# A change to a kernel

A Trainium2 kernel in raw Bass. Each change is traced through the code before it is run; then its result is given, and at the end why.

## The inputs

From the reference program:

~~~python
D_MODEL = 2048
BATCH = 1
SEQ = 256
DEPTH = 1
HEAD_DIM = 128
N_HEADS_A = D_MODEL // (2 * HEAD_DIM)
N_KV_A = 2
N_HEADS_B = D_MODEL // (2 * HEAD_DIM)
N_KV_B = 2
N_HEADS = N_HEADS_A + N_HEADS_B
MIX_WIDTH = N_HEADS * HEAD_DIM
IDX_HEADS = 16
IDX_DIM = 64
TOPK_MAX = 256
WINDOW = 128
Q_BLOCK = 128
D_FF = 11 * D_MODEL // 4
CONV_WIDTH = 3
N_MOD = 6
EPS = 1e-6
NEG = -1e30
IN_WIDTH = (N_HEADS_A * HEAD_DIM + 2 * N_KV_A * HEAD_DIM + IDX_HEADS * IDX_DIM + IDX_DIM + IDX_HEADS
            + N_HEADS_B * HEAD_DIM + 2 * N_KV_B * HEAD_DIM)
kernel_name = "hymba_dsa_swa_sink_alibi_convffn_adaln"
_drawn_inputs = setup_inputs
def setup_inputs(seed: int = 0) -> dict:
    key = jax.random.key(seed)
    ks = jax.random.split(key, 16)
    f32 = jnp.float32
    D = D_MODEL
    nrm = lambda k, shape, s: jax.random.normal(k, shape, f32) * s
    return {
        "x": nrm(ks[0], (BATCH, SEQ, D), 1.0),
        "c": nrm(ks[1], (BATCH, D), 1.0),
        "w_ada": nrm(ks[2], (DEPTH, D, N_MOD * D), 0.5 * D ** -0.5),
        "b_ada": nrm(ks[3], (DEPTH, N_MOD * D), 0.02),
        "g_mix": 1.0 + nrm(ks[4], (DEPTH, D), 0.02),
        "w_in": nrm(ks[5], (DEPTH, D, IN_WIDTH), D ** -0.5),
        "sinks": nrm(ks[6], (DEPTH, N_HEADS_B), 1.0),
        "w_o": nrm(ks[7], (DEPTH, MIX_WIDTH, D), MIX_WIDTH ** -0.5),
        "g_ffn": 1.0 + nrm(ks[8], (DEPTH, D), 0.02),
        "w_gate": nrm(ks[9], (DEPTH, D, D_FF), D ** -0.5),
        "w_up": nrm(ks[10], (DEPTH, D, D_FF), D ** -0.5),
        "conv_w": nrm(ks[11], (DEPTH, CONV_WIDTH, D_FF), CONV_WIDTH ** -0.5),
        "conv_b": nrm(ks[12], (DEPTH, D_FF), 0.02),
        "w_down": nrm(ks[13], (DEPTH, D_FF, D), D_FF ** -0.5),
        "g_final": 1.0 + nrm(ks[14], (D,), 0.02),
    }
def setup_inputs(seed=0):
    import zlib
    import numpy as np
    out = dict(_drawn_inputs(seed))
    spreads = {}
    factors = {'g_mix': 3.582, 'sinks': 8.372, 'g_ffn': 8.0, 'conv_b': 23.875, 'g_final': 7.625}
    for name, (base, spread) in spreads.items():
        noise = np.random.default_rng([zlib.crc32(name.encode()), seed]).standard_normal(out[name].shape)
        drawn = base * np.exp(spread * noise) if base else spread * noise
        out[name] = __import__('jax').numpy.asarray(drawn.astype(out[name].dtype))
    for name, factor in factors.items():
        out[name] = (out[name] * factor).astype(out[name].dtype)
    return out
~~~

## The kernel

This version passes the check below. Parts that the changes do not touch are left out, as marked.

~~~python
from contextlib import ExitStack
import concourse.bass as bass
from concourse import mybir
ALU = mybir.AluOpType
ACT = mybir.ActivationFunctionType
AX = mybir.AxisListType
F32 = mybir.dt.float32
F32R = mybir.dt.float32r
P = 128
D = 2048
S = 256
HD = 128
KT = D // P
NB = S // P
# ... lines 15 to 20 left out
F = 11 * D // 4
FT = F // P
EPS = 1e-6
NEG = -1e30
TAKEN = -3e38
NQ = 4
QT = KT // NQ
CW = 512
CT = CW // P
RAW = 4
PAIR = 4
PASSES = F // CW
SMALL = IDXD + IDXH
IN_W = 2 * (HEADS + 2 * KV) * HD + IDXH * IDXD + SMALL
T_QA, T_KA, T_VA, T_QI, T_KI, T_QB, T_KB, T_VB = 0, 8, 10, 12, 20, 21, 29, 31
# ... lines 36 to 42 left out
SHIFT1, SCALE1, GATE1, SHIFT2, SCALE2, GATE2 = range(6)
SEG_ADA0 = ("A" * 8 + "W", 1)
# ... lines 45 to 47 left out
UNIT_KINDS = ["Q" + "A" * (1 + (u % 4 == 1)) + "W" * (u >= 6) for u in range(8)]
SEG_MID = ("".join(INDEX_KINDS) + "Q" * 4 + "".join(UNIT_KINDS) + "AWW" * 2 + "AW" * 6 + "W" * 4, 1)
SEG_UP0 = ("W" * 8, 1)
SEG_FFN_1 = ("WWWAWWWAWWWAWWWA", 1)
SEG_FFN_A = ("WWWAWWWAWWWAWWWA", 3)
SEG_FFN = ("W" * 12, 6)
SEG_LAST = ("W" * 4, 1)
SEGS = [SEG_ADA0, SEG_IN, SEG_IN3, SEG_MID, SEG_UP0, SEG_FFN_1, SEG_FFN_A, SEG_FFN, SEG_LAST]
# ... lines 56 to 61 stand in the diff
        self.kinds, self.times = SEGS[index]
        self.before = {k: sum(s.count(k) * t for s, t in SEGS[:index]) for k in "AWQ"}
        self.start = sum(len(s) * t for s, t in SEGS[:index])
    def number(self, j, i=0):
# ... lines 66 to 70 left out
    def of_kind(self, k, j, i=0):
        return self.before[k] + i * self.kinds.count(k) + self.kinds[:j + 1].count(k)
    def pair(self, j):
        return (self.of_kind("W", j) - 1) % PAIR
    def js(self, k):
        return [j for j, x in enumerate(self.kinds) if x == k]
ADA0, IN, IN3, MID, UP0, FFN_1, FFN_A, FFN, LAST = (Stream(n) for n in range(len(SEGS)))
def program(nc, x, c, w_ada, b_ada, g_mix, w_in, sinks, w_o, g_ffn, w_gate, w_up, conv_w, conv_b,
            w_down, g_final, out):
    ctx = ExitStack()
    with ctx:
        def sb(name, shape, dt=F32):
            return ctx.enter_context(nc.sbuf_tensor(name, shape, dt))
        def sem(name):
            return ctx.enter_context(nc.semaphore(name))
        x_sb = sb("x_sb", [P, NB, D])
        op_hi = sb("op_hi", [P, KT, S], F32R)
        op_lo = sb("op_lo", [P, KT, S], F32R)
        raw = sb("raw", [P, RAW, 2048])
# ... lines 90 to 97 left out
        with nc.sbuf_tensor("rows", [44, 6, P], F32) as rows:
            pass
        gate_row = sb("gate_row", [P, D])
# ... lines 101 to 103 left out
        ident = sb("ident", [P, P])
        ones = sb("ones", [P, P])
        b_rows = sb("b_rows", [24, CW])
# ... lines 107 to 111 left out
        mod_b = sb("mod_b", [P, KT])
        sink_row = sb("sink_row", [P, HEADS])
        stat = sb("stat", [P, 11])
# ... lines 115 to 146 left out
        ps = ctx.enter_context(nc.psum_tensor("ps", [P, 8, 512], F32))
# ... lines 148 to 153 left out
        w_used = sem("w_used")
# ... lines 155 to 158 left out
        const_ready = sem("const_ready")
# ... lines 160 to 164 left out
        cols_ps = sem("cols_ps")
        cols_ready = sem("cols_ready")
        sq_done = sem("sq_done")
        var_done = sem("var_done")
        root_done = sem("root_done")
        rstd_done = sem("rstd_done")
# ... lines 171 to 185 left out
        gate_ps = sem("gate_ps")
# ... lines 187 to 202 left out
        o_hi = sem("o_hi")
        o_lo = sem("o_lo")
        mix_step = sem("mix_step")
        rows2_ps = sem("rows2_ps")
# ... lines 207 to 212 stand in the diff
        silu_done = sem("silu_done")
        gu_done = sem("gu_done")
        act_hi_done = sem("act_hi_done")
        act_split = sem("act_split")
        y_added = sem("y_added")
        gate2_ps = sem("gate2_ps")
        gate2_done = sem("gate2_done")
# ... lines 220 to 226 stand in the diff
        def unit_bias(u):
            if u % 3 == 2:
                return bias
            if u % 3 == 0:
                return h32
            return xn.rearrange("p b (a k) -> p (b a) k", k=S)
        def in_chunk(q, w):
            return w_in[0, bass.ds(q * CW, CW), WIN_COL[w]:WIN_COL[w] + CW]
        def quarter(ap):
            return ap.rearrange("(k p) n -> p k n", p=P)
        def used(seg, count):
            return PAIR + count + (2 if seg in (FFN_1, FFN_A, FFN, LAST) else 0)
        UP_END = PAIR + UP0.of_kind("W", 7)
        def split(count):
            return count + RAW
        def sums(count, seg=None):
            if seg is None and GATE1_END < count <= SHIFT2_END:
                return PAIRED + GATE1_END + 2 * (count - GATE1_END)
            if seg is IN or seg is None and count <= PAIRED:
                return 2 * count
            if seg is None and count <= GATE1_END:
                return PAIRED + count
            return PAIRED + count + SHIFT2_END - GATE1_END
        PAIRED = IN3.before["A"]
# ... lines 251 to 254 left out
        def _(sp):
            segs = [ADA0, IN, IN3, MID, UP0, FFN_1, FFN_A, FFN, LAST]
            def load(seg, j, i, src, tiles=QT):
                waits = []
                if seg is not ADA0 or j >= RAW:
# ... lines 260 to 268 left out
                    for kind, count in need.items():
                        what, count = {"A": (ada_sum, sums(count, seg if seg.times > 1 else None)),
                                       "W": (w_split, split(count)), "Q": (q_used, count)}[kind]
                        waits.append((what, sp.lower_val(count)))
                if len(waits) == 2:
                    sp.wait_ge(*waits[1])
                dst = raw[:, seg.slot(j), :].rearrange("p (k n) -> p k n", k=tiles)
                if isinstance(src, list):
# ... lines 277 to 279 left out
                    sp.dma_start(dst[:, 1], src[1]).then_inc(pair_in[seg.slot(j)], 16)
# ... lines 281 to 296 left out
            with sp.Fori(0, 3) as q:
# ... lines 298 to 303 left out
                sp.wait_ge(ki_split, q + 1)
                sp.wait_ge(ki_in, 16)
# ... lines 306 to 314 left out
            mid_a = iter([ada(GATE1, n) for n in range(8, KT)] + [
                w_ada[0, n * 2 * P:(n + 1) * 2 * P, SHIFT2 * D + h * 1024:SHIFT2 * D + (h + 1) * 1024]
# ... lines 317 to 320 left out
            for j, kind in enumerate(MID.kinds):
                tiles = 2 if kind == "W" or j in MID.js("A")[8:] else 1
                load(MID, j, 0, next({"A": mid_a, "Q": mid_q, "W": mid_w}[kind]), tiles)
            def up(g, n):
                w = (w_gate, w_up)[n % 2]
                return quarter(w[0, (n // 2) * CW:(n // 2 + 1) * CW, bass.ds(g * CW, CW)])
            def down(g, n):
                return w_down[0, bass.ds(g * CW + (n % 2) * 2 * P, 2 * P),
                              (n // 2) * 1024:(n // 2 + 1) * 1024].rearrange("(k p) n -> p k n", p=P)
            def ffn_body(seg, i, g):
# ... lines 331 to 333 left out
                for j, kind in enumerate(seg.kinds):
                    if kind == "A":
                        load(seg, j, i, ada(GATE2, (g - 1) * QT + a), 1)
# ... lines 337 to 340 left out
            for n in range(8):
                load(UP0, n, 0, up(0, n))
            ffn_body(FFN_1, 0, 1)
            with sp.Fori(0, FFN_A.times) as i:
                ffn_body(FFN_A, i, i + 2)
            with sp.Fori(0, FFN.times) as i:
                ffn_body(FFN, i, i + 2 + FFN_A.times)
            for n in range(4):
# ... lines 349 to 359 stand in the diff
            nc.gpsimd.memset(ident[:, :], 0.0).then_inc(const_ready, 1)
            pool.wait_ge(const_ready, 1)
            nc.gpsimd.affine_select(out=ident[:, :], in_=ident[:, :], compare_op=ALU.not_equal, fill=1.0,
# ... lines 363 to 369 stand in the diff
            nc.gpsimd.iota(dist[:, P:3 * P], pattern=[[-1, S]], base=P, channel_multiplier=1,
                           allow_small_or_imprecise_dtypes=True).then_inc(masks_ready, 1)
            nc.gpsimd.memset(mask_c[:, :], 0.0).then_inc(masks_ready, 1)
# ... lines 373 to 384 left out
            for u in range(8):
                g, b = divmod(u, NB)
                w = P * (b + 1)
                m = slice(b * P, b * P + w)
# ... lines 389 to 392 left out
                for r in range(4):
                    slope = SLOPE[2 * (4 * (g % KV) + r) + (1 if g < KV else 0)]
                    nc.gpsimd.tensor_scalar(unit_bias(u)[:, r, 0:w], dist[:, m], -slope, None, ALU.mult)\
                        .then_inc(alibi_done, 1)
                pool.wait_ge(alibi_done, 4 * (u + 1))
                for r in range(4):
                    ins = nc.gpsimd.tensor_tensor(unit_bias(u)[:, r, 0:w], unit_bias(u)[:, r, 0:w],
                                                  (mask_w if g < KV else mask_a)[:, m], ALU.add)
# ... lines 401 to 406 stand in the diff
                m = seg.of_kind("W", j, i)
                act.wait_ge(raw_in[seg.slot(j)], 16 * seg.loads(j, i))
                act.wait_ge(w_used, used(seg, m - PAIR))
                nc.scalar.copy(pair_hi[seg.pair(j)][:, :], raw[:, seg.slot(j), :]).then_inc(w_hi, 1)
# ... lines 411 to 413 left out
            def squares(n, b, h, banks):
                if n == 0 and (b or h):
                    act.wait_ge(sq_done, 2 * b + h)
                nc.scalar.activation(ps[:, banks:banks + 2, :].rearrange("p a n -> p (a n)"),
                                     x_sb[:, b, h * 1024:(h + 1) * 1024], ACT.Square,
                                     accum_out=stat[:, 2 * h + b:2 * h + b + 1]).then_inc(sq_done, 1)
            def load_root():
                nc.scalar.activation(stat[:, 10:11], ones[:, 0:1], ACT.Sqrt)
            def root(n):
                act.wait_ge(var_done, 2 * (n + 1))
                nc.scalar.activation(stat[:, 6:8], stat[:, 4:6], ACT.Sqrt).then_inc(root_done, 1)
            def normalise(q, n, norm):
                act.wait_ge(rstd_done, norm + 1)
                if later(n):
                    act.wait_ge(xnT_ready, n)
                for b in range(NB):
                    ins = nc.scalar.activation(xn[:, b, :], x_sb[:, b, bass.ds(q * CW, CW)], ACT.Copy,
                                               scale=stat[:, 8 + b:9 + b])
                ins.then_inc(xn_ready, 1)
            act.dma_start(c_rows[:, :], c[0, :].rearrange("(k p) -> k p", p=P)).then_inc(c_in, 16)
            for b in range(NB):
                act.dma_start(x_sb[:, b, :], x[0, b * P:(b + 1) * P, :]).then_inc(x_in[b], 16)
            act.wait_ge(c_in, 16)
            nc.scalar.activation(c_rows[:, :], c_rows[:, :], ACT.Silu).then_inc(c_act, 1)
            act.dma_start(b_rows[:, :], b_ada[0, :].rearrange("(k p) -> k p", p=CW)).then_inc(rows_in, 16)
# ... lines 439 to 445 left out
            act.dma_start(sink_row[:, :], sinks[0:1, :].to_broadcast([P, HEADS])).then_inc(sink_in, 16)
# ... lines 447 to 468 left out
            act.wait_ge(ki_added, NQ)
            act.wait_ge(win_added, NQ * NWIN + 2)
# ... lines 471 to 483 left out
            def exps(u):
# ... lines 485 to 487 left out
                for r in range(4):
                    ins = nc.scalar.activation(logit[:, u % 2, r, 0:w], logit[:, u % 2, r, 0:w], ACT.Exp,
                                               bias=nmx[:, u % 2, r:r + 1], accum_out=den[:, u % 2, r:r + 1])
                if g < KV:
                    ins = nc.scalar.activation(sink_e[:, u % 2, :], sink_d[:, u % 2, :], ACT.Exp)
                ins.then_inc(e_done, 1)
# ... lines 494 to 507 left out
            for u in range(8):
# ... lines 509 to 513 left out
                else:
                    split_hi(MID, MID.js("W")[u - 6])
            output(7)
            for n, j in enumerate(MID.js("W")):
                if n >= 2:
                    split_hi(MID, j)
                if n >= 4 and n < 8:
                    act.wait_ge(gate_ps, n - 3)
                    nc.scalar.copy(gate_row[:, (n - 4) * CW:(n - 3) * CW], ps[:, GATE_BANK[n - 4], :])\
                        .then_inc(gate_done, 1)
                if n == 12:
                    load_root()
                if n in (13, 14):
# ... lines 527 to 532 stand in the diff
            root(1)
            def second(q):
                act.wait_ge(h_ready, NQ + q + 1)
                nc.scalar.copy(op_hi[:, QT * q:QT * q + QT, :], h32[:, :, :]).then_inc(h_hi, 1)
            normalise(0, NQ, 1)
            for q in range(NQ):
# ... lines 539 to 546 stand in the diff
                    if n == 0:
                        act.wait_ge(w_used, UP_END + 12 * g)
                    if n >= 2:
                        act.wait_ge(conv_step, 2 * CT * g + 2 * (n - 1))
                    nc.scalar.activation(conv[:, t, :], ps[:, base + t // 2, (t % 2) * S:(t % 2) * S + S], ACT.Identity,
                                         bias=cols[:, C_B, bass.ds(g * CT + t, 1)],
                                         scale=cols[:, C_W2, bass.ds(g * CT + t, 1)]).then_inc(conv_a, 1)
# ... lines 554 to 556 left out
                act.wait_ge(w_used, UP_END + 2 + 12 * g)
                nc.scalar.copy(act_hi[:, :, :], conv[:, :, :]).then_inc(act_hi_done, 1)
            def ffn_body(seg, i, g):
                for n, j in enumerate(seg.js("W")):
                    split_hi(seg, j, i)
                    if n == (2 if seg is FFN_1 else 1):
                        conv_tail(g - 1)
            ffn_body(FFN_1, 0, 1)
# ... lines 565 to 568 left out
            split_hi(LAST, 0)
            split_hi(LAST, 1)
            conv_tail(PASSES - 1)
            act.wait_ge(gate2_ps, 1)
            nc.scalar.copy(gate_row[:, :], ps[:, 0:4, :].rearrange("p a n -> p (a n)")).then_inc(gate2_done, 1)
# ... lines 574 to 589 stand in the diff
            def link(ins):
                chained[0] += 1
                ins.then_inc(chain, 1)
                dve.wait_ge(chain, chained[0])
            def split_lo(seg, j, i=0):
                dve.wait_ge(w_hi, seg.of_kind("W", j, i))
                nc.vector.tensor_tensor(pair_lo[seg.pair(j)][:, :], raw[:, seg.slot(j), :],
                                        pair_hi[seg.pair(j)][:, :].bitcast(F32), ALU.subtract).then_inc(w_split, 1)
            def add_ada(seg, j, i, acc, k, pairs=False):
                n = seg.of_kind("A", j, i)
                dve.wait_ge(raw_in[seg.slot(j)], 16 * seg.loads(j, i))
                for t in range(2 if pairs else 1):
                    tile = 2 * k + t if pairs else k
                    w = raw[:, seg.slot(j), t * 1024:(t + 1) * 1024] if pairs else raw[:, seg.slot(j), :]
# ... lines 604 to 610 stand in the diff
                        ins = nc.vector.scalar_tensor_tensor(acc, w, col, acc, ALU.mult, ALU.add)
                    ins.then_inc(ada_sum, 1)
            def paired_loads(seg, j, i):
                if seg is ADA0:
                    return j // RAW + 1
                own = [a for a in seg.js("A") if a % RAW == j % RAW]
                return 2 + own.index(j) + 1 + i * len(own)
            nc.vector.memset(ps[:, 0:4, :], 0.0).then_inc(bank_zero, 1)
            dve.wait_ge(cols_ps, 1)
# ... lines 620 to 633 stand in the diff
                dve.wait_ge(mod_ps, n + 1)
                sc, sh = (b_cols[:, :, bass.ds(v * NQ + q, 1)].rearrange("p t a -> p (t a)")
                          for v in (SCALE1, SHIFT1))
                to_s, to_b = (m[:, bass.ds(q * QT, QT)] for m in (mod_s, mod_b))
                nc.vector.tensor_tensor(to_s, ps[:, 7, QT:2 * QT], sc, ALU.add).then_inc(mod_done, 1)
                nc.vector.tensor_tensor(to_b, ps[:, 7, 0:QT], sh, ALU.add).then_inc(mod_done, 1)
                dve.wait_ge(mod_done, 3 * n + 2)
                nc.vector.scalar_tensor_tensor(to_s, to_s, 1.0, cols[:, C_GM, bass.ds(q * QT, QT)],
                                               ALU.add, ALU.mult).then_inc(mod_done, 1)
                dve.wait_ge(mod_done, 3 * n + 3)
            def modulate(q, n, tile):
                bank = 0 if isinstance(n, int) and n >= NQ else 5
                dve.wait_ge(xnT_ready, n + 1)
                if later(n):
                    dve.wait_ge(h_lo, n)
                for t in range(QT):
                    ins = nc.vector.tensor_scalar(h32[:, t, :], ps[:, bank + t // 2, (t % 2) * S:(t % 2) * S + S],
                                                  mod_s[:, bass.ds(q * QT + t, 1)], mod_b[:, bass.ds(q * QT + t, 1)],
                                                  ALU.mult, ALU.add)
                ins.then_inc(h_ready, 1)
                dve.wait_ge(h_hi, n + 1)
                dve.wait_ge(h_ready, n + 1)
                nc.vector.tensor_tensor(op_lo[:, bass.ds(tile, QT), :], h32[:, :, :],
                                        op_hi[:, bass.ds(tile, QT), :].bitcast(F32), ALU.subtract).then_inc(h_lo, 1)
            for j in range(8):
                add_ada(ADA0, j, 0, ada_acc[:, :, :].rearrange("p v n -> p (v n)"), j, True)
                if j == 5:
                    dve.wait_ge(cols_ps, 2)
# ... lines 662 to 673 left out
            def add_window(v, w):
                dve.wait_ge(w_used, used(IN, v))
                b = 2 * (w % 2)
                dst = proj[:, WIN_TILE[w]:WIN_TILE[w] + CT, :]
                nc.vector.tensor_tensor(dst, dst, ps[:, b:b + 2, :].rearrange("p a (t n) -> p (a t) n", t=2),
                                        ALU.add).then_inc(win_added, 1)
            def in_phase(seg, i, q):
                a, w = 0, 1
                for j, kind in enumerate(seg.kinds):
# ... lines 683 to 697 left out
                    if w == 5:
                        dve.wait_ge(ki_used, q + 1)
                        nc.vector.tensor_tensor(proj[0:SMALL, T_KI, :], proj[0:SMALL, T_KI, :],
                                                ps[0:SMALL, 4, 0:S], ALU.add).then_inc(ki_added, 1)
# ... lines 702 to 713 left out
            for n in range(NB):
                dve.wait_ge(vT_ps, 1)
                ins = nc.vector.tensor_copy(v_tok[:, n, :, :], ps[:, 4 + n, :].rearrange("p (a d) -> p a d", a=4))
            ins.then_inc(v_ready, 1)
            nc.vector.tensor_scalar(w_tok[:, :, :], ps[:, 6, 0:2 * P].rearrange("p (b n) -> p b n", b=NB),
                                    (IDXD ** -0.5) * (IDXH ** -0.5), None, ALU.mult).then_inc(v_ready, 1)
# ... lines 720 to 727 left out
            for n in range(8):
# ... lines 729 to 731 left out
                for r in range(4):
                    head = 4 * hh + (0, 2, 1, 3)[r]
                    wcol = w_tok[:, blk, IDXD + head:IDXD + head + 1]
                    if hh == 0 and r == 0:
                        ins = nc.vector.tensor_scalar(score[:, blk, 0:w], logit[:, n % 2, r, 0:w], wcol, None,
                                                      ALU.mult)
                    else:
                        ins = nc.vector.scalar_tensor_tensor(score[:, blk, 0:w], logit[:, n % 2, r, 0:w], wcol,
                                                             score[:, blk, 0:w], ALU.mult, ALU.add)
                    ins.then_inc(idx_sum, 1)
# ... lines 742 to 746 left out
            def topk_step(blk, ins):
                ins.then_inc(topk_done[blk], 1)
# ... lines 749 to 751 left out
            part = [slice(0, P), slice(P, 3 * P)]
# ... lines 753 to 772 left out
            def front(u):
# ... lines 774 to 779 left out
                for r in range(4):
                    head = 4 * (g % KV) + r
                    least = sink_row[:, head:head + 1] if g < KV else -3e38
                    ins = nc.vector.tensor_tensor_reduce(logit[:, u % 2, r, 0:w],
# ... lines 784 to 787 left out
                ins = nc.vector.tensor_scalar(nmx[:, u % 2, :], mx[:, u % 2, :], -1.0, None, ALU.mult)
                if g < KV:
                    ins = nc.vector.tensor_tensor(sink_d[:, u % 2, :], sink_row[:, 4 * g:4 * g + 4],
                                                  mx[:, u % 2, :], ALU.subtract)
                ins.then_inc(lg_done, 1)
            def back(u):
# ... lines 794 to 799 left out
                for r in range(4):
                    ins = nc.vector.tensor_scalar(logit[:, u % 2, r, 0:w], logit[:, u % 2, r, 0:w],
                                                  rden[:, u % 2, r:r + 1], None, ALU.mult)
                ins.then_inc(p_ready, 1)
# ... lines 804 to 827 left out
            def add_mix(h):
                dve.wait_ge(w_used, used(MID, MID.of_kind("W", MID.js("W")[8 * h + 7])))
                if h == 0:
                    dve.wait_ge(gate_done, NQ)
                for b in range(NB):
                    bank = 4 * h + 2 * b
                    step = 4 * h + 2 * b
                    mixed = ps[:, bank:bank + 2, :].rearrange("p a n -> p (a n)")
                    tmp = h32[:, :, :].rearrange("p a n -> p (a n)")
                    nc.vector.tensor_tensor(tmp, mixed, gate_row[:, h * 1024:(h + 1) * 1024], ALU.mult)\
                        .then_inc(mix_step, 1)
                    dve.wait_ge(mix_step, step + 1)
                    dst = x_sb[:, b, h * 1024:(h + 1) * 1024]
                    nc.vector.tensor_tensor(dst, dst, tmp, ALU.add).then_inc(mix_step, 1)
                    dve.wait_ge(mix_step, step + 2)
            def mod2(vec, bank, dst):
                n = 0 if vec == SCALE2 else 1
                if n == 0:
                    dve.wait_ge(q_used, KT)
                else:
                    dve.wait_ge(rows2_ps, 1)
                nc.vector.tensor_copy(xn[:, n, :], ps[:, bank, :]).then_inc(rows2_done, 1)
            def mod2_columns(vec, bank, dst):
                n = 0 if vec == SCALE2 else 1
                dve.wait_ge(mod2_ps, n + 1)
                to = dst[:, :].rearrange("p (j t) -> p t j", j=NQ)
                nc.vector.tensor_tensor(to, ps[:, bank, :].rearrange("p (t j x) -> p t j x", t=QT, j=NQ)[:, :, :, 0],
                                        b_cols[:, :, vec * NQ:vec * NQ + NQ], ALU.add).then_inc(mod2_done, 1)
                dve.wait_ge(mod2_done, n + 1)
            w = 2
            for j in range(MID.js("W")[1] + 1, len(MID.kinds)):
# ... lines 859 to 862 left out
                split_lo(MID, j)
                if w == 3:
                    mod2(SCALE2, 7, mod_s)
                if w == 6:
                    mod2_columns(SCALE2, 4, mod_s)
                    link(nc.vector.scalar_tensor_tensor(mod_s[:, :], mod_s[:, :], 1.0, cols[:, C_GF, 0:KT],
                                                        ALU.add, ALU.mult))
# ... lines 870 to 885 stand in the diff
                    dve.wait_ge(conv_a, g * CT + n + 1)
                    for lag, tap in ((1, C_W1), (2, C_W0)):
                        gate_ps_t = ps[:, base + t // 2, (t % 2) * S:(t % 2) * S + S - lag]
                        ins = nc.vector.scalar_tensor_tensor(conv[:, t, lag:S], gate_ps_t,
                                                             cols[:, tap, bass.ds(g * CT + t, 1)],
                                                             conv[:, t, lag:S], ALU.mult, ALU.add)
                        ins.then_inc(conv_step, 1)
                        dve.wait_ge(conv_step, g * 2 * CT + 2 * n + lag)
                dve.wait_ge(silu_done, g + 1)
                nc.vector.tensor_tensor(conv[:, :, :], conv[:, :, :],
                                        ps[:, base + 2:base + 4, :].rearrange("p a (t n) -> p (a t) n", t=2),
                                        ALU.mult).then_inc(gu_done, 1)
# ... lines 898 to 901 left out
            def add_y(h, count):
                dve.wait_ge(w_used, count)
                dst = y[:, :, h * 1024:(h + 1) * 1024]
                nc.vector.tensor_tensor(dst, dst, ps[:, 4:8, :].rearrange("p (b a) n -> p b (a n)", b=NB),
                                        ALU.add).then_inc(y_added, 1)
            def ffn_body(seg, i, g):
                a = 0
                w_js = seg.js("W")
                w = 0
                for j, kind in enumerate(seg.kinds):
                    if kind == "A":
                        add_ada(seg, j, i, gate_row[:, :], (g - 1) * QT + a)
                        a += 1
                        continue
                    split_lo(seg, j, i)
                    if w == (2 if seg is FFN_1 else 1):
                        conv_taps(g - 1)
                    if w == 3 and seg is not FFN_1:
                        add_y(1, used(seg, seg.of_kind("W", w_js[0], i) - 1))
                    if w == 8:
                        add_y(0, used(seg, seg.of_kind("W", w_js[5], i)))
                    w += 1
            dve.wait_ge(y_zero, 1)
            ffn_body(FFN_1, 0, 1)
# ... lines 926 to 929 left out
            split_lo(LAST, 0)
            split_lo(LAST, 1)
            conv_taps(PASSES - 1)
            add_y(1, used(LAST, LAST.of_kind("W", 0) - 1))
            split_lo(LAST, 2)
            split_lo(LAST, 3)
            steps = [0]
            def step(ins):
# ... lines 938 to 971 stand in the diff
                nc.tensor.matmul(dst, s_hi, m_hi, start=first, stop=False, skip_group_check=True)
                nc.tensor.matmul(dst, s_hi, m_lo, start=False, stop=False, skip_group_check=True)
                return nc.tensor.matmul(dst, s_lo, m_hi, start=False, stop=last, skip_group_check=True)
            pe.wait_ge(const_ready, 2)
            pe.wait_ge(c_act, 1)
            nc.tensor.transpose(ps[:, 7, 0:KT], c_rows[:, :], ident[0:KT, 0:KT]).then_inc(cols_ps, 1)
            pe.wait_ge(const_ready, 4)
            pe.wait_ge(rows_in, 16 * 7)
            for n in range(6):
                nc.tensor.transpose(ps[:, 6, n * 44:(n + 1) * 44], rows[0:44, n, :], ident[0:44, 0:44])
            for t in range(QT):
                mm = nc.tensor.transpose(ps[:, 6, 6 * 44 + t * 24:6 * 44 + (t + 1) * 24],
                                         b_rows[:, t * P:(t + 1) * P], ident[0:24, 0:24])
            mm.then_inc(cols_ps, 1)
            pe.wait_ge(cols_ready, 3)
            pe.sem_inc(w_used, PAIR)
            def turn_xn(n):
                bank = 0 if isinstance(n, int) and n >= NQ else 5
# ... lines 990 to 992 left out
                for t in range(QT):
                    for b in range(NB):
                        mm = nc.tensor.transpose(ps[:, bank + t // 2, (t % 2) * S + b * P:(t % 2) * S + (b + 1) * P],
                                                 xn[:, b, t * P:(t + 1) * P], ident[:, :])
                mm.then_inc(xnT_ready, 1)
            def reduce_mods(n):
# ... lines 999 to 1001 left out
                for half in range(2):
                    for t in range(QT):
                        mm = nc.tensor.matmul(ps[:, 7, half * QT + t:half * QT + t + 1],
                                              ada_acc[:, half, t * P:(t + 1) * P], ones[:, 0:1],
                                              start=True, stop=True, skip_group_check=True)
                mm.then_inc(mod_ps, 1)
            turn_xn(0)
            reduce_mods(0)
            def in_window(q, w):
# ... lines 1011 to 1013 left out
                for k in range(QT):
                    for t in range(CT):
                        s = slice(k * CW + t * P, k * CW + (t + 1) * P)
                        mm = three(ps[:, 2 * (w % 2) + t // 2, (t % 2) * S:(t % 2) * S + S],
                                   hi[:, s], lo[:, s], op(op_hi, q, k), op(op_lo, q, k),
                                   k == 0 and t % 2 == 0, k == QT - 1)
                mm.then_inc(w_used, 1)
            def op(half, q, k):
                return half[:, bass.ds(q * QT + k, 1), :].rearrange("p a n -> p (a n)")
            def in_small(q):
                pe.wait_ge(ki_split, q + 1)
                for k in range(QT):
                    mm = three(ps[0:SMALL, 4, 0:S], ki_hi[:, k, :], ki_lo[:, k, :], op(op_hi, q, k), op(op_lo, q, k),
                               k == 0, k == QT - 1)
                mm.then_inc(ki_used, 1)
# ... lines 1029 to 1041 left out
            pe.wait_ge(win_added, NQ * NWIN + 2)
            pe.wait_ge(ki_added, NQ)
# ... lines 1044 to 1046 left out
            for b in range(NB):
                mm = nc.tensor.transpose(ps[:, 6, b * P:(b + 1) * P], proj[:, T_KI, b * P:(b + 1) * P], ident[:, :])
            mm.then_inc(vT_ps, 1)
            scale2_js = MID.js("Q")
            def scale2(n):
                j = scale2_js[n]
                pe.wait_ge(raw_in[MID.slot(j)], 16 * MID.loads(j))
                for m in range(NQ):
                    mm = nc.tensor.matmul(ps[32 * m:32 * m + 32, 7, :], silu_c[:, n:n + 1].to_broadcast([P, 32]),
                                          raw[:, MID.slot(j), m * CW:(m + 1) * CW],
                                          start=(n == 0), stop=(n == KT - 1), skip_group_check=True)
                mm.then_inc(q_used, 1)
            pe.wait_ge(dup_in, 16)
            for n in range(8):
# ... lines 1061 to 1064 left out
                for odd in range(2):
                    rows_ = slice(IDXD * odd, IDXD * odd + IDXD)
                    keys = ki_dup[rows_, 0:w] if odd else proj[rows_, T_KI, 0:w]
                    for m in range(2):
                        t = T_QI + 2 * hh + m
                        mm = nc.tensor.matmul(ps[:, 2 * (n % 2) + odd, m * S:m * S + w],
                                              proj[rows_, t, blk * P:(blk + 1) * P], keys, start=True, stop=True)
                mm.then_inc(idx_ps, 1)
                if "Q" in INDEX_KINDS[n]:
                    scale2(n // 2)
            def logits(u):
# ... lines 1076 to 1083 left out
                for r in range(4):
                    mm = nc.tensor.matmul(ps[:, 2 * (u % 2) + r // 2, (r % 2) * S:(r % 2) * S + w],
                                          proj[:, q0 + 4 * (g % KV) + r, b * P:(b + 1) * P],
                                          proj[:, k0 + g % KV, 0:w], start=True, stop=True)
                mm.then_inc(lg_ps, 1)
            def turn(u):
# ... lines 1090 to 1093 left out
                for kt in range(u % NB + 1):
                    for r in range(4):
                        mm = nc.tensor.transpose(ps[:, 4 + kt, r * P:(r + 1) * P],
                                                 logit[:, u % 2, r, kt * P:(kt + 1) * P], ident[:, :])
                mm.then_inc(pT_ps, 1)
            def values(u):
# ... lines 1100 to 1103 left out
                for kt in range(b + 1):
                    mm = nc.tensor.matmul(ps[:, 6, :], v_tok[:, kt, g, :], probT[:, kt, :],
                                          start=(kt == 0), stop=(kt == b))
                mm.then_inc(o_ps, 1)
# ... lines 1108 to 1117 left out
            def down_chunk(seg, j, i, s_hi, s_lo, tile, bank, first, last):
                pe.wait_ge(w_split, split(seg.of_kind("W", j, i)))
                hi, lo = pair_hi[seg.pair(j)], pair_lo[seg.pair(j)]
                for k in range(2):
                    for b in range(NB):
                        tok = slice(b * P, (b + 1) * P)
                        for n, (st, w) in enumerate(((s_hi, hi), (s_hi, lo), (s_lo, hi))):
                            for a in range(2):
                                mm = nc.tensor.matmul(ps[:, bank + 2 * b + a, :], st[:, tile + k, tok],
                                                      w[:, k * 1024 + a * CW:k * 1024 + (a + 1) * CW],
                                                      start=(first and k == 0 and n == 0),
                                                      stop=(last and k == 1 and n == 2), skip_group_check=True)
                mm.then_inc(w_used, 1)
            def shift2_rows(bank):
                for m in range(NQ):
                    total = ada_acc[:, m, :] if m < 2 else y[:, 1, (m - 2) * CW:(m - 1) * CW]
                    mm = nc.tensor.matmul(ps[32 * m:32 * m + 32, bank, :], ones[:, 0:32], total,
                                          start=True, stop=True)
                mm.then_inc(rows2_ps, 1)
            def to_columns(n, bank):
                pe.wait_ge(rows2_done, n + 1)
                for t in range(QT):
                    mm = nc.tensor.transpose(ps[:, bank, t * P:(t + 1) * P], xn[:, n, t * P:(t + 1) * P],
                                             ident[:, :])
                mm.then_inc(mod2_ps, 1)
            for n, j in enumerate(MID.js("W")):
# ... lines 1144 to 1146 left out
                if n == 8:
                    pe.wait_ge(gate_done, NQ)
                    pe.wait_ge(mod2_done, 1)
                down_chunk(MID, j, 0, op_hi, op_lo, 2 * MIX_PAIRS[pr], 4 * h, pr == 0, pr == 7)
                if 3 <= n < 7:
                    m = n - 3
                    pe.wait_ge(ada_sum, sums(GATE1_END))
# ... lines 1154 to 1163 stand in the diff
                    pe.wait_ge(sq_done, 2 * NB + 2)
                    pe.wait_ge(ada_sum, sums(SHIFT2_END))
                    shift2_rows(0)
            to_columns(1, 1)
            def up_chunk(seg, j, i, n, inc=1):
                base = 4 if seg is UP0 else 0
                pe.wait_ge(w_split, split(seg.of_kind("W", j, i)))
                hi, lo = pair_hi[seg.pair(j)], pair_lo[seg.pair(j)]
                q = n // 2
                for k in range(QT):
                    for t in range(CT):
                        cs = slice(k * CW + t * P, k * CW + (t + 1) * P)
                        mm = three(ps[:, base + 2 * (n % 2) + t // 2, (t % 2) * S:(t % 2) * S + S],
                                   hi[:, cs], lo[:, cs], op_hi[:, q * QT + k, :], op_lo[:, q * QT + k, :],
                                   q == 0 and k == 0 and t % 2 == 0, q == NQ - 1 and k == QT - 1)
                mm.then_inc(w_used, inc)
            turn_xn(NQ)
            turn_xn(NQ + 1)
            for n in range(8):
                if n in (1, 3):
                    turn_xn(NQ + 2 + n // 2)
                pe.wait_ge(h_lo, NQ + n // 2 + 1)
                up_chunk(UP0, n, 0, n, 3 if n == 7 else 1)
            def ffn_body(seg, i, g):
                js = seg.js("W")
                for n in range(4):
                    if n == 0 and seg is not FFN_1:
                        pe.wait_ge(conv_step, 2 * CT * g)
                    if n == 1 and seg is not FFN_1:
# ... lines 1193 to 1195 left out
                if seg is not FFN_1:
                    pe.wait_ge(y_added, 2 * g - 2)
# ... lines 1198 to 1201 left out
                pe.wait_ge(y_added, 2 * g - 1)
                for n in range(2):
                    down_chunk(seg, js[10 + n], i, act_hi, act_lo, 2 * n, 4, n == 0, n == 1)
            ffn_body(FFN_1, 0, 1)
# ... lines 1206 to 1208 left out
                ffn_body(FFN, i, i + 2 + FFN_A.times)
            pe.wait_ge(ada_sum, sums(FFN.before["A"]))
            for n in range(NQ):
                if n == 0:
# ... lines 1213 to 1222 stand in the diff
            for n in range(2):
                down_chunk(LAST, n, 0, act_hi, act_lo, 2 * n, 4, n == 0, n == 1)
            pe.wait_ge(gate2_done, 1)
            for n in range(2):
                down_chunk(LAST, 2 + n, 0, act_hi, act_lo, 2 * n, 0, n == 0, n == 1)
_INS = ['x', 'c', 'w_ada', 'b_ada', 'g_mix', 'w_in', 'sinks', 'w_o', 'g_ffn', 'w_gate', 'w_up', 'conv_w',
        'conv_b', 'w_down', 'g_final']
_OUTS = [((1, S, D), 'float32')]
# ... lines 1231 to 1248 left out
~~~

## The check

Each version is built for the chip and then run in the instruction-level simulator with its race detector on. The run must end, and the outputs must be finite and agree with the reference within bounds. A version can fail by a data race, a semaphore race, a deadlock, NaN or inf, wrong values, a read of memory that it has not written, or a refusal by the build. The simulator fills memory that was never written with NaN and refuses most reads of bytes that still belong to an earlier tile.

## Change 1, to the kernel above

~~~diff
--- before.py
+++ after.py
@@ -56,6 +56,7 @@
 def later(n):
     return not (isinstance(n, int) and n == 0)
 MIX_PAIRS = [4, 5, 6, 7, 0, 1, 2, 3]
+UP_AHEAD = 3
 GATE_BANK = [5, 6, 5, 6]
 class Stream:
     def __init__(self, index):
@@ -207,6 +208,8 @@
         rows2_done = sem("rows2_done")
         mod2_ps = sem("mod2_ps")
         mod2_done = sem("mod2_done")
+        gate_zero = sem("gate_zero")
+        gate_begun = sem("gate_begun")
         y_zero = sem("y_zero")
         conv_a = sem("conv_a")
         conv_step = sem("conv_step")
@@ -220,7 +223,8 @@
         x_step = sem("x_step")
         gf_in = sem("gf_in")
         gained = sem("gained")
-        y_ready = [sem(f"y_ready{b}") for b in range(NB)]
+        y_out = sem("y_out")
+        y_ready = sem("y_ready")
         out_done = sem("out_done")
         chain = sem("chain")
         C_GM, C_GF, C_W0, C_W1, C_W2, C_B = range(6)
@@ -349,11 +353,10 @@
                 load(LAST, n, 0, down(PASSES - 1, n), 2)
             sp.wait_ge(w_split, split(LAST.of_kind("W", 0)))
             sp.dma_start(raw[:, 0, :], g_final[None, :].to_broadcast([P, D])).then_inc(gf_in, 16)
-            for h in range(2):
-                for b in range(NB):
-                    half = slice(h * 1024, (h + 1) * 1024)
-                    sp.wait_ge(y_ready[b], h + 1)
-                    sp.dma_start(out[0, b * P:(b + 1) * P, half], raw[:, 2 + b, half]).then_inc(out_done, 16)
+            for b, h, done, count in ((0, 0, y_out, 1), (0, 1, y_out, 2), (1, 0, y_ready, 1), (1, 1, y_out, 3)):
+                half = slice(h * 1024, (h + 1) * 1024)
+                sp.wait_ge(done, count)
+                sp.dma_start(out[0, b * P:(b + 1) * P, half], raw[:, 2 + b, half]).then_inc(out_done, 16)
             sp.wait_ge(out_done, 16 * NB * 2)
         @block.gpsimd
         def _(pool):
@@ -363,7 +366,10 @@
                                     base=0, pattern=[[-1, P]], channel_multiplier=1).then_inc(const_ready, 1)
             nc.gpsimd.memset(rows[:, :, :], 0.0).then_inc(const_ready, 1)
             nc.gpsimd.memset(ones[:, :], 1.0).then_inc(const_ready, 1)
+            nc.gpsimd.memset(gate_row[:, :], 0.0).then_inc(gate_zero, 1)
             nc.gpsimd.memset(proj[:, :, :], 0.0).then_inc(proj_zero, 1)
+            pool.wait_ge(gate_zero, 1)
+            pool.dma_start(gate_row[0:1, :], b_ada[0:1, GATE1 * D:(GATE1 + 1) * D]).then_inc(gate_begun, 16)
             pool.wait_ge(w_used, used(IN3, NQ * NWIN))
             nc.gpsimd.iota(dist[:, 0:P], pattern=[[-1, P]], base=0, channel_multiplier=1,
                            allow_small_or_imprecise_dtypes=True)
@@ -401,6 +407,10 @@
                 ins.then_inc(bias_ready, 1)
             pool.wait_ge(rows2_ps, 1)
             nc.gpsimd.memset(y[:, :, :], 0.0).then_inc(y_zero, 1)
+            pool.wait_ge(mix_step, 8)
+            nc.gpsimd.memset(gate_row[:, :], 0.0).then_inc(gate_zero, 1)
+            pool.wait_ge(gate_zero, 2)
+            pool.dma_start(gate_row[0:1, :], b_ada[0:1, GATE2 * D:(GATE2 + 1) * D]).then_inc(gate_begun, 16)
         @block.scalar
         def _(act):
             def split_hi(seg, j, i=0):
@@ -527,6 +537,8 @@
                     b = n - 13
                     act.wait_ge(mix_step, 2 * b + 2)
                     squares(1, b, 0, 2 * b)
+            for n in range(UP_AHEAD):
+                split_hi(UP0, n)
             for b in range(NB):
                 act.wait_ge(mix_step, 6 + 2 * b)
                 squares(1, b, 1, 4 + 2 * b)
@@ -539,8 +551,8 @@
                 if q < NQ - 1:
                     normalise(q + 1, NQ + q + 1, 1)
                 second(q)
-                split_hi(UP0, 2 * q)
-                split_hi(UP0, 2 * q + 1)
+                split_hi(UP0, UP_AHEAD + q)
+            split_hi(UP0, 7)
             def conv_tail(g):
                 base = 4 if isinstance(g, int) and g == 0 else 0
                 for n, t in enumerate(TILE_ORDER):
@@ -574,16 +586,19 @@
             split_hi(LAST, 2)
             split_hi(LAST, 3)
             load_root()
-            for h in range(2):
-                for b in range(NB):
-                    act.wait_ge(x_step, 6 + 4 * h + 2 * b)
-                    squares(2, b, h, 4 - 4 * h + 2 * b)
-            root(2)
-            act.wait_ge(rstd_done, 3)
-            act.wait_ge(gained, 4)
-            for h in range(2):
-                half = raw[:, 3, h * 1024:(h + 1) * 1024]
-                nc.scalar.activation(half, half, ACT.Copy, scale=stat[:, 9:10]).then_inc(y_ready[1], 1)
+            for b in range(NB):
+                act.wait_ge(x_step, 6 + 2 * b)
+                squares(2, b, 0, 4 + 2 * b)
+            for b in range(NB):
+                act.wait_ge(x_step, 10 + 2 * b)
+                squares(2, b, 1, 2 * b)
+                act.wait_ge(var_done, 6 + 2 * b)
+                nc.scalar.activation(stat[:, 6 + b:7 + b], stat[:, 4 + b:5 + b], ACT.Sqrt).then_inc(root_done, 1)
+                act.wait_ge(rstd_done, 3 + b)
+                act.wait_ge(gained, 3 + b)
+                for h in range(b, 2):
+                    half = raw[:, 2 + b, h * 1024:(h + 1) * 1024]
+                    nc.scalar.activation(half, half, ACT.Copy, scale=stat[:, 8 + b:9 + b]).then_inc(y_out, 1)
         @block.vector
         def _(dve):
             chained = [0]
@@ -604,7 +619,10 @@
                     if t and seg is not MID:
                         dve.wait_ge(pair_in[seg.slot(j)], 16 * paired_loads(seg, j, i))
                     col = silu_c[:, bass.ds(tile, 1)]
-                    if isinstance(tile, int) and tile == 0:
+                    if seg in (IN3, FFN_1) and tile == 0:
+                        dve.wait_ge(gate_begun, 16 if seg is IN3 else 32)
+                        ins = nc.vector.scalar_tensor_tensor(acc, w, col, acc, ALU.mult, ALU.add)
+                    elif isinstance(tile, int) and tile == 0:
                         ins = nc.vector.tensor_scalar(acc, w, col, None, ALU.mult)
                     else:
                         dve.wait_ge(ada_sum, sums(n - 1, seg if seg.times > 1 else None) + t)
@@ -620,14 +638,12 @@
             nc.vector.tensor_copy(silu_c[:, :], ps[:, 7, 0:KT]).then_inc(cols_ready, 1)
             dve.sem_inc(w_split, RAW)
             dve.wait_ge(cols_ready, 1)
-            def rms(n, meanwhile=None):
+            def rms(n):
                 dve.wait_ge(sq_done, 2 * NB * (n + 1))
                 nc.vector.tensor_tensor(stat[:, 4:6], stat[:, 0:2], stat[:, 2:4], ALU.add).then_inc(var_done, 1)
                 dve.wait_ge(var_done, 2 * n + 1)
                 nc.vector.tensor_scalar(stat[:, 4:6], stat[:, 4:6], 1.0 / D, EPS, ALU.mult, ALU.add)\
                     .then_inc(var_done, 1)
-                if meanwhile:
-                    meanwhile(1, 1)
                 dve.wait_ge(root_done, n + 1)
                 nc.vector.reciprocal(stat[:, 8:10], stat[:, 6:8]).then_inc(rstd_done, 1)
             def mod_columns(q, n):
@@ -870,16 +886,17 @@
                 if w == 11:
                     add_mix(0)
                 w += 1
-            mod2(SHIFT2, 0, mod_b)
+            for n in range(UP_AHEAD):
+                split_lo(UP0, n)
+                if n == 1:
+                    mod2(SHIFT2, 0, mod_b)
             add_mix(1)
             mod2_columns(SHIFT2, 1, mod_b)
             rms(1)
-            modulate(0, NQ, 0)
             for q in range(NQ):
-                split_lo(UP0, 2 * q)
-                split_lo(UP0, 2 * q + 1)
-                if q < NQ - 1:
-                    modulate(q + 1, NQ + q + 1, QT * (q + 1))
+                modulate(q, NQ + q, QT * q)
+                split_lo(UP0, UP_AHEAD + q)
+            split_lo(UP0, 7)
             def conv_taps(g):
                 base = 4 if isinstance(g, int) and g == 0 else 0
                 for n, t in enumerate(TILE_ORDER):
@@ -938,34 +955,46 @@
                 steps[0] += 1
                 ins.then_inc(x_step, 1)
                 dve.wait_ge(x_step, steps[0])
+            def scaled(b, half):
+                step(nc.vector.tensor_tensor(y[:, b, half], y[:, b, half], gate_row[:, half], ALU.mult))
+                step(nc.vector.tensor_tensor(x_sb[:, b, half], x_sb[:, b, half], y[:, b, half], ALU.add))
+            def last_gain(b, half):
+                nc.vector.tensor_tensor(raw[:, 2 + b, half], x_sb[:, b, half], raw[:, 0, half], ALU.mult)\
+                    .then_inc(gained, 1)
+            halves = slice(0, 1024), slice(1024, 2048)
             dve.wait_ge(gate2_done, 1)
             dve.wait_ge(y_added, 2 * PASSES - 2)
             for b in range(NB):
-                step(nc.vector.tensor_tensor(y[:, b, :], y[:, b, :], gate_row[:, :], ALU.mult))
-                step(nc.vector.tensor_tensor(x_sb[:, b, :], x_sb[:, b, :], y[:, b, :], ALU.add))
-            def last_gain(b, h):
-                half = slice(h * 1024, (h + 1) * 1024)
-                nc.vector.tensor_tensor(raw[:, 2 + b, half], x_sb[:, b, half], raw[:, 0, half], ALU.mult)\
-                    .then_inc(gained, 1)
-            for h in range(2):
-                dve.wait_ge(w_used, used(LAST, LAST.of_kind("W", 2 * h + 1)))
-                half = slice(h * 1024, (h + 1) * 1024)
-                for b in range(NB):
-                    bank = 4 - 4 * h + 2 * b
-                    part = ps[:, bank:bank + 2, :].rearrange("p a n -> p (a n)")
-                    step(nc.vector.tensor_tensor(y[:, b, half], part, gate_row[:, half], ALU.mult))
-                    step(nc.vector.tensor_tensor(x_sb[:, b, half], x_sb[:, b, half], y[:, b, half], ALU.add))
-                if h == 0:
-                    dve.wait_ge(gf_in, 16)
-                    for b in range(NB):
-                        last_gain(b, 0)
-            last_gain(0, 1)
-            rms(2, last_gain)
-            dve.wait_ge(rstd_done, 3)
+                scaled(b, halves[1])
+            add_y(0, used(LAST, LAST.of_kind("W", 1)))
+            dve.wait_ge(y_added, 2 * PASSES - 1)
+            for b in range(NB):
+                scaled(b, halves[0])
+            dve.wait_ge(gf_in, 16)
+            for b in range(NB):
+                last_gain(b, halves[0])
+            dve.wait_ge(w_used, used(LAST, LAST.of_kind("W", 3)))
+            for b in range(NB):
+                part = ps[:, 2 * b:2 * b + 2, :].rearrange("p a n -> p (a n)")
+                step(nc.vector.tensor_tensor(y[:, b, halves[1]], part, gate_row[:, halves[1]], ALU.mult))
+                if b == 1:
+                    dve.wait_ge(root_done, 3)
+                    nc.vector.reciprocal(stat[:, 8:9], stat[:, 6:7]).then_inc(rstd_done, 1)
+                step(nc.vector.tensor_tensor(x_sb[:, b, halves[1]], x_sb[:, b, halves[1]], y[:, b, halves[1]],
+                                             ALU.add))
+                last_gain(b, halves[1])
+                dve.wait_ge(sq_done, 2 * NB * 2 + NB + b + 1)
+                nc.vector.tensor_tensor(stat[:, 4 + b:5 + b], stat[:, b:b + 1], stat[:, 2 + b:3 + b], ALU.add)\
+                    .then_inc(var_done, 1)
+                dve.wait_ge(var_done, 5 + 2 * b)
+                nc.vector.tensor_scalar(stat[:, 4 + b:5 + b], stat[:, 4 + b:5 + b], 1.0 / D, EPS,
+                                        ALU.mult, ALU.add).then_inc(var_done, 1)
+            dve.wait_ge(root_done, 4)
+            nc.vector.reciprocal(stat[:, 9:10], stat[:, 7:8]).then_inc(rstd_done, 1)
+            dve.wait_ge(rstd_done, 4)
             dve.wait_ge(gained, 4)
-            for h in range(2):
-                half = raw[:, 2, h * 1024:(h + 1) * 1024]
-                nc.vector.tensor_scalar(half, half, stat[:, 8:9], None, ALU.mult).then_inc(y_ready[0], 1)
+            out_half = raw[:, 3, halves[0]]
+            nc.vector.tensor_scalar(out_half, out_half, stat[:, 9:10], None, ALU.mult).then_inc(y_ready, 1)
         @block.tensor
         def _(pe):
             def three(dst, s_hi, s_lo, m_hi, m_lo, first, last, more=True):
@@ -1154,10 +1183,7 @@
                     if m >= 2:
                         pe.wait_ge(gate_done, m - 1)
                     nc.tensor.matmul(ps[:, GATE_BANK[m], :], ones[:, :], gate_row[:, m * CW:(m + 1) * CW],
-                                     start=True, stop=False)
-                    nc.tensor.matmul(ps[:, GATE_BANK[m], :],
-                                     ident[0:24, GATE1 * NQ + m:GATE1 * NQ + m + 1].to_broadcast([24, P]),
-                                     b_rows[:, :], start=False, stop=True).then_inc(gate_ps, 1)
+                                     start=True, stop=True).then_inc(gate_ps, 1)
                 if n == 4:
                     to_columns(0, 4)
                 if n == 14:
@@ -1213,10 +1239,8 @@
                     pe.wait_ge(conv_step, 2 * CT * PASSES)
                 if n == 2:
                     pe.wait_ge(gu_done, PASSES)
-                nc.tensor.matmul(ps[:, n, :], ones[:, :], gate_row[:, n * CW:(n + 1) * CW], start=True, stop=False)
-                mm = nc.tensor.matmul(ps[:, n, :],
-                                      ident[0:24, GATE2 * NQ + n:GATE2 * NQ + n + 1].to_broadcast([24, P]),
-                                      b_rows[:, :], start=False, stop=True)
+                mm = nc.tensor.matmul(ps[:, n, :], ones[:, :], gate_row[:, n * CW:(n + 1) * CW],
+                                      start=True, stop=True)
             mm.then_inc(gate2_ps, 1)
             pe.wait_ge(act_split, PASSES)
             pe.wait_ge(y_added, 2 * PASSES - 2)
~~~

### Trace

1. The hunks in order.
- `UP_AHEAD = 3`.
- New semaphores `gate_zero`, `gate_begun`, `y_out` and a single `y_ready`.
- SP: the four output stores are reordered and their waits changed.
- Pool, early: memset of `gate_row`, then a DMA of the GATE1 bias into `gate_row[0:1, :]`.
- Pool, late: the same for GATE2 after `mix_step` 8.
- ACT: `split_hi(UP0, 0..2)` moves ahead of the second squares; the others follow `second(q)`; new tail using `stat` columns 0 to 9, `raw` slots 2 and 3.
- DVE: tile 0 of IN3 and FFN_1 now accumulates; `rms` loses `meanwhile`; UP0 `split_lo` order; new tail.
- PE: the bias matmuls from `b_rows` go, for GATE1 (banks 5, 6) and GATE2 (banks 0 to 3).

2. Output stores. ACT's tail for b = 0 runs `for h in range(b, 2)`, so halves 0 and 1 give `y_out` 1 and 2. For b = 1 it runs h = 1 only, giving 3. DVE scales `raw[:, 3, halves[0]]` and gives `y_ready` 1. SP waits (0,0) 1, (0,1) 2, (1,0) `y_ready` 1, (1,1) 3. Every half is covered by the increment of its own writer.

3. Early Pool memset: who else owns the bytes of `gate_row`? The allocation reads:
`with nc.sbuf_tensor("rows", [44, 6, P], F32) as rows:` / `pass` / `gate_row = sb("gate_row", [P, D])`.
The block of `rows` ends before `gate_row` is allocated, with nothing allocated between. Its space, 6 * 128 * 4 = 3072 bytes per partition, is returned, and `gate_row`, 8192 bytes per partition, starts in it. The name `rows` is still used afterwards, so the two names share bytes 0 to 3071 of `gate_row` on partitions 0 to 43.

4. Who uses `rows`, and when? Pool writes it with `nc.gpsimd.memset(rows[:, :, :], 0.0).then_inc(const_ready, 1)`, the third increment, then `ones`, the fourth. PE waits `pe.wait_ge(const_ready, 4)` and `pe.wait_ge(rows_in, 16 * 7)`, then reads `rows[0:44, n, :]` in six transposes, which end at `cols_ps` 2. The seven `rows_in` DMAs include `b_rows` on ACT; the others are in lines left out, yet the PE wait shows that they precede the transposes.

5. What orders the new memset with those reads? Pool's sequence is memset `rows`, memset `ones`, memset `gate_row`, with no wait in between. `gate_zero` is waited on only by Pool. PE's waits stop at `const_ready` 4, which is the increment of `ones`; the memset of `gate_row` comes after it. Pool does not wait for `cols_ps` 2. Thus PE's read of `rows` and Pool's write of the same bytes are unordered in both directions. No wait outside Pool names `gate_zero`, so the DMAs into `rows` do not wait for it directly either.

6. Did the old code have such a write? Its first write of `gate_row` was DVE's tile 0 in IN3, a `tensor_scalar`, long after DVE's wait on `cols_ps` 2 in the ADA0 loop (`if j == 5: dve.wait_ge(cols_ps, 2)`). That order covered the alias. The new memset and the bias DMA on partition 0 do not inherit it: Pool's next wait on other engines is `w_used` for IN3, after both.

7. Tile 0 on DVE. `dve.wait_ge(gate_begun, 16 ...)` for IN3 and 32 for FFN_1. The second DMA is issued only after `mix_step` 8, which DVE gives after IN3, so its increments cannot meet the first wait. `add_mix` makes 2 * NB = 4 increments per h, 8 in all, so the late memset follows the last read of GATE1. The bias is on one row, and `ones` sums 128 rows, so it enters once; the removed matmuls are replaced properly.

8. UP0 lead. MID has 16 W chunks (2 + 4 + 6 + 4). `split_hi(UP0, 0)` waits for MID's 13th chunk, UP0 2 for the 15th. PE's chunk 14 increments before its waits on `sq_done` 6 and the SHIFT2 sum, and ACT gives `sq_done` 5 and 6 inside the MID loop. DVE takes lo 0 and 1, then `rows2_ps`, then lo 2. At q = 1, hi 4 waits for UP0 chunk 0, which needs only `h_lo` NQ + 1. Hi 6 needs chunk 2, with `h_lo` NQ + 2, and hi 7 needs chunk 3; `turn_xn(NQ + 3)` comes ahead of chunk 3 in PE's queue. No cycle appears.

9. Tail counts. DVE steps: `scaled` on half 1 gives `x_step` 1 to 4, on half 0 gives 5 to 8, the last pieces 9 to 12. ACT waits 6 and 8, then 10 and 12: each follows its own add. `sq_done` reaches 8 before the tail, and DVE waits 11 and 12. `var_done` starts at 4: waits 5 and 7 on DVE, 6 and 8 on ACT. `root_done` 3 and 4 and `rstd_done` 3 and 4 match. `gained` goes half 0 twice, then 3 for b = 0 and 4 for b = 1, as ACT waits.

10. Tail banks. `add_y` reads banks 4 to 7 before the halves-0 steps; the squares then write 4 to 7 while PE fills 0 to 3. The last squares use 0, 1 after step 10 while DVE reads 2, 3, and 2, 3 after step 12. The Trainium skill's PSUM page forbids two engines in one bank and quadrant together; these pairs stay apart.

11. Weighing. The ring of UP0 and the tail hold on the printed lines. The early `memset(gate_row)` overlaps `rows`, which DMAs fill and PE transposes with no ordering against Pool, at the very start of the run. Should the memset land late it would also spoil the norm gains and conv taps, but the race is met first and on any schedule. Forecast: the race detector reports Pool's write of `gate_row` against the accesses of `rows`. The remaining doubt is whether the allocator reuses the freed space, which the odd `with ... pass` strongly suggests.

Verdict before the run: it fails with a data race (chance of passing: 5 in 100).

### Result

The version failed with a data race.

~~~text
RaceCondition: Single-core race (core 0)
WRITE(gate_row) without proper synchronization with prior op WRITE(rows) which is Pool instruction #8, but this WRITE is only synchronized with Pool instructions through #5.
Prior Instruction I-591 :  PL Memset out=[dt.float32@rows_set:[[768, 44], [1, 768]]] mode=Const constant=0  update:S[const_ready]++1
Current Instruction I-593 :  PL Memset out=[dt.float32@gate_row_set:[[2048, 128], [1, 2048]]] mode=Const constant=0  update:S[gate_zero]++1
~~~

## Trying a fix

Steps 3 to 5 found it: I-593, the early `memset(gate_row)`, overwrites bytes of `rows` behind I-591, Pool #8, while synchronised only through #5. Pool must wait for `cols_ps` 2, after PE's reads. The late memset follows `mix_step` 8 and needs nothing; `proj` is cleared before the wait.

~~~diff
--- before.py
+++ after.py
@@ -367,6 +367,7 @@
             nc.gpsimd.memset(rows[:, :, :], 0.0).then_inc(const_ready, 1)
             nc.gpsimd.memset(ones[:, :], 1.0).then_inc(const_ready, 1)
+            nc.gpsimd.memset(proj[:, :, :], 0.0).then_inc(proj_zero, 1)
+            pool.wait_ge(cols_ps, 2)
             nc.gpsimd.memset(gate_row[:, :], 0.0).then_inc(gate_zero, 1)
-            nc.gpsimd.memset(proj[:, :, :], 0.0).then_inc(proj_zero, 1)
             pool.wait_ge(gate_zero, 1)
             pool.dma_start(gate_row[0:1, :], b_ada[0:1, GATE1 * D:(GATE1 + 1) * D]).then_inc(gate_begun, 16)
~~~

PE reaches `cols_ps` 2 only after `const_ready` 4 and `rows_in` 112, so the wait covers Pool's clear, the DMAs into `rows` and all six reads. Both needed Pool increments precede the wait, and the printed Pool lines issue no `rows` DMA behind it, so no cycle arises. The bias DMA still follows `gate_zero` 1. The remaining risk is a later fault in the UP0 lead or the new tail, although their counts agree. Chance of passing: 87 in 100.

The patched version passed the check.

The run confirms that the wait on `cols_ps` 2 removes the race; the patched version was not run on a chip. The patch cures the fault and keeps the whole change. It gives up only the overlap of the `gate_row` clear and its bias DMA with the loads of `rows` and PE's opening transposes. The move of the `proj` memset was not tested alone. That the wait also covers every load into `rows` is inferred from PE's `rows_in` wait, since those loads are in lines left out.

## Why change 1 failed

The deciding rule comes from the message: program order on Pool does not count as completion. Before the change, the first write of `gate_row` was DVE's, behind its own `cols_ps` 2 wait.

The reported pair alone is harmless: both write zero from start partition 0, and by the GPSIMD page each core finishes its share before the next instruction. The missing wait also left the memset and the bias DMA unordered with the loads and PE reads of `rows`. A chip could therefore lose gains or taps (not run).

The trace in hindsight. The forecast was right. Steps 3 and 5 decided it: the shared bytes, and the memset with no wait after `ones`. Step 5 noted "with no wait in between" but followed only the PE reads and the DMAs. The checker stopped earlier, at Pool's own memset of `rows`, a pair the trace never judged. Step 4 inferred the loads of `rows` from PE's wait, since their lines are left out. The first result settled step 11's doubt whether the allocator reuses the freed space, but nothing about the UP0 ring or the tail in steps 8 to 10. The patched version keeps both, and there they passed the simulator.

To carry over. When a change adds an earlier first write to a buffer, check whether it reuses the space of a freed one, and check that waits, directly or through another engine, order the new write after every conflicting access to the old name. The checker does not take Pool's queue order as such an order.
